# A change to a kernel

A Trainium2 kernel in Tile. Each change is traced through the code before it is run; then its result is given, and at the end why.

## The inputs

From the reference program:

~~~python
D_MODEL = 1024
BATCH = 1
SEQ = 2048
DEPTH = 1
N_META = 16
D_SSD = D_MODEL
SSD_HEAD_DIM = 64
SSD_HEADS = D_SSD // SSD_HEAD_DIM
SSD_GROUPS = 4
SSD_STATE = 128
SSD_CONV_K = 4
SSD_CHUNK = 128
SSD_CONV_DIM = D_SSD + 2 * SSD_GROUPS * SSD_STATE
GLA_HEADS = 4
GLA_DK = D_MODEL // 2
GLA_DV = D_MODEL
GLA_HEAD_K = GLA_DK // GLA_HEADS
GLA_HEAD_V = GLA_DV // GLA_HEADS
GLA_GATE_RANK = 16
GLA_GATE_TEMP = 16.0
GLA_CHUNK = 64
N_BRANCH = 2
D_BRANCH = D_MODEL
IN_WIDTHS = (
    D_SSD,
    SSD_CONV_DIM,
    SSD_HEADS,
    GLA_DK,
    GLA_DK,
    GLA_DV,
    GLA_DV,
    GLA_GATE_RANK,
    N_BRANCH * D_MODEL,
)
N_IN = sum(IN_WIDTHS)
EPS = 1e-6
kernel_name = "hybrid_ssd_gla_gated_merge"
_drawn_inputs = setup_inputs
def setup_inputs(seed: int = 0) -> dict:
    key = jax.random.key(seed)
    ks = jax.random.split(key, 16)
    f32 = jnp.float32
    nrm = jax.random.normal
    x = nrm(ks[0], (BATCH, SEQ, D_MODEL), f32)
    meta_tokens = nrm(ks[1], (N_META, D_MODEL), f32)
    norm_w = 1.0 + 0.02 * nrm(ks[2], (DEPTH, D_MODEL), f32)
    w_in = nrm(ks[3], (DEPTH, D_MODEL, N_IN), f32) * D_MODEL ** -0.5
    conv_w = nrm(ks[4], (DEPTH, SSD_CONV_K, SSD_CONV_DIM), f32) * SSD_CONV_K ** -0.5
    conv_b = 0.02 * nrm(ks[5], (DEPTH, SSD_CONV_DIM), f32)
    dt_init = jnp.exp(jax.random.uniform(ks[6], (DEPTH, SSD_HEADS), f32,
                                         minval=math.log(1e-3), maxval=math.log(1e-1)))
    dt_bias = dt_init + jnp.log(-jnp.expm1(-dt_init))
    a_log = jnp.log(jax.random.uniform(ks[7], (DEPTH, SSD_HEADS), f32, minval=1.0, maxval=16.0))
    d_skip = 1.0 + 0.1 * nrm(ks[8], (DEPTH, SSD_HEADS), f32)
    ssd_norm_w = 1.0 + 0.02 * nrm(ks[9], (DEPTH, D_SSD), f32)
    gla_gate_w2 = nrm(ks[10], (DEPTH, GLA_GATE_RANK, GLA_DK), f32) * GLA_GATE_RANK ** -0.5
    gla_gate_b = 0.5 * nrm(ks[11], (DEPTH, GLA_DK), f32)
    gla_norm_w = 1.0 + 0.02 * nrm(ks[12], (DEPTH, GLA_HEAD_V), f32)
    w_branch = nrm(ks[13], (DEPTH, N_BRANCH, D_BRANCH, D_MODEL), f32) * D_BRANCH ** -0.5
    w_out = nrm(ks[14], (DEPTH, D_MODEL, D_MODEL), f32) * D_MODEL ** -0.5
    final_norm_w = 1.0 + 0.02 * nrm(ks[15], (D_MODEL,), f32)
    return {"x": x, "meta_tokens": meta_tokens, "norm_w": norm_w, "w_in": w_in,
            "conv_w": conv_w, "conv_b": conv_b, "dt_bias": dt_bias, "a_log": a_log,
            "d_skip": d_skip, "ssd_norm_w": ssd_norm_w, "gla_gate_w2": gla_gate_w2,
            "gla_gate_b": gla_gate_b, "gla_norm_w": gla_norm_w, "w_branch": w_branch,
            "w_out": w_out, "final_norm_w": final_norm_w}
def setup_inputs(seed=0):
    import zlib
    import numpy as np
    out = dict(_drawn_inputs(seed))
    spreads = {}
    factors = {'norm_w': 3.013,
     'conv_b': 19.448,
     'ssd_norm_w': 200.0,
     'gla_norm_w': 106.192,
     'final_norm_w': 23.433,
     'd_skip': 62.073}
    for name, (base, spread) in spreads.items():
        noise = np.random.default_rng([zlib.crc32(name.encode()), seed]).standard_normal(out[name].shape)
        drawn = base * np.exp(spread * noise) if base else spread * noise
        out[name] = __import__('jax').numpy.asarray(drawn.astype(out[name].dtype))
    for name, factor in factors.items():
        out[name] = (out[name] * factor).astype(out[name].dtype)
    return out
~~~

## The kernel

This version passes the check below. Parts that the changes do not touch are left out, as marked.

~~~python
from contextlib import ExitStack
import concourse.bass as bass
import concourse.tile as tile
from concourse import mybir
from concourse._compat import with_exitstack
F32 = mybir.dt.float32
F32R = mybir.dt.float32r
BF16 = mybir.dt.bfloat16
U8 = mybir.dt.uint8
AF = mybir.ActivationFunctionType
ALU = mybir.AluOpType
P = 128
D = 1024
KT = 8
META = 16
BLK = 512
NCH = BLK // P
SG = 4
GH = 4
NH = 16
EPS = 1e-6
NWR = 3
NSQ = 5
NT4 = 5
NACT = 8
NC1 = 6
LEVELS = (64, 32, 16, 8, 4, 2)
NMSK = len(LEVELS) + 1
QSCALE = 128.0 ** -0.5
ITEMP = 1.0 / 16.0
T_SSD = 0
T_GLA = 16
T_GATE = 32
@with_exitstack
def trunk_kernel(ctx: ExitStack, tc: tile.TileContext, xm, xmt, w_feat, w_tok, w_zm, w_br, w_o,
                 cf32, cmsk, pvec, fnw, hvec, gw2, out):
    nc = tc.nc
    seq = xm.shape[0] - META
    nblk = seq // BLK
    cnt = [0]
    def mk(pool, shape, dt, tag, **kw):
        cnt[0] += 1
        return pool.tile(shape, dt, tag=tag, name=f"{tag}_{cnt[0]}", **kw)
    base = ctx.enter_context(tc.tile_pool(name="base", bufs=1))
    wdram = ctx.enter_context(tc.tile_pool(name="wdram", bufs=1, space=bass.MemoryType.DRAM))
    dpool = ctx.enter_context(tc.tile_pool(name="dpool", bufs=2, space=bass.MemoryType.DRAM))
    mhalf = base.tile([P, 4], F32, name="mhalf")
    nc.vector.memset(mhalf, -0.5)
    def left(name):
        return wdram.tile([P, BLK], F32, tag=name, name=name, bufs=1)
    u_left = [[left(f"u_{b}_{kt}") for kt in range(KT)] for b in range(nblk)]
    y_left = [[[left(f"y{n}_{b}_{kt}") for kt in range(KT)] for b in range(nblk)] for n in range(2)]
    HB = BLK // 2
    UNIT = 2 * BLK
    nsb = seq // UNIT
    def make_sums(pool, tag, nb, braw, sums, j, c, store):
        cs = slice(c * HB, (c + 1) * HB)
        pair = [mk(pool, [P, 512], F32, tag, bufs=nb).rearrange("p (i c) -> p i c", i=2) for _ in range(2)]
        for r, (k, t) in zip((t[:, i] for t in pair for i in range(2)), ((0, 1), (0, 0), (1, 1), (1, 0))):
            nc.sync.dma_start(r, braw(4 * k + j, t)[:, cs])
        yield
        (b12, b11), (b22, b21) = [(t[:, 0], t[:, 1]) for t in pair]
        for o, x, y in ((b11, b12, b11), (b12, b22, b12), (b22, b22, b11), (b21, b21, b22)):
            nc.gpsimd.tensor_tensor(o, x, y, op=ALU.subtract)
        yield
        for dst, src in zip(sums, pair):
            store.dma_start(dst[j][:, :, cs], src)
    def new_sums(name):
        return [[wdram.tile([P, 2, BLK], F32, tag=f"{name}_t{i}_{j}", name=f"{name}_t{i}_{j}", bufs=1)
                 for j in range(4)] for i in range(2)]
    def braw_u(s):
        return lambda k, t: u_left[2 * s + t][k]
    def braw_y(n, s):
        return lambda k, t: y_left[n][2 * s + t][k]
    def braw_o(k, t):
        return w_o[t, :, k * BLK:(k + 1) * BLK]
    sums = {**{("g", s): (braw_u(s), new_sums(f"gate{s}")) for s in range(nsb)},
            **{("b", n, s): (braw_y(n, s), new_sums(f"br{n}{s}")) for n in range(2) for s in range(nsb)},
            ("o",): (braw_o, new_sums("out"))}
    beside = {(1, 0): ("o",), (1, 4): ("g", 0)}
    late = []
    for s in range(nsb):
        b = 2 * s + 2
        if b < nblk:
            beside.update({(b, 0): ("b", 0, s), (b, 4): ("b", 1, s)})
        else:
            late += [("b", 0, s), ("b", 1, s)]
        if 0 < s:
            beside[b - 1, 0] = ("g", s)
    first = ExitStack()
    upool = first.enter_context(tc.tile_pool(name="upool", bufs=2))
    wpool = first.enter_context(tc.tile_pool(name="wpool", bufs=3))
    bpool = first.enter_context(tc.tile_pool(name="bpool", bufs=1))
    wk = first.enter_context(tc.tile_pool(name="wk", bufs=2))
    sm = first.enter_context(tc.tile_pool(name="sm", bufs=4))
    const = first.enter_context(tc.tile_pool(name="const", bufs=1))
    pj = first.enter_context(tc.tile_pool(name="pj", bufs=3, space=bass.MemoryType.PSUM))
    pt = first.enter_context(tc.tile_pool(name="pt", bufs=3, space=bass.MemoryType.PSUM))
    pc = first.enter_context(tc.tile_pool(name="pc", bufs=2, space=bass.MemoryType.PSUM))
    def bank(pool, tag):
        return mk(pool, [P, 512], F32, tag)
    cst = const.tile([P, 4, P], F32, name="cst")
    ident = cst[:, 0, :]
    tri = cst[:, 1, :]
    tris = cst[:, 2:4, :]
    pv = const.tile([P, 118], F32, name="pv")
    norm_w = pv[:, 0:8]
    conv_w = pv[:, 8:72].rearrange("p (t k) -> p t k", k=4)
    conv_b = pv[:, 72:88]
    ssd_w = pv[:, 88:96]
    gla_w = pv[:, 96:98]
    gate_b = pv[:, 98:102]
    d_skip = pv[:, 102:118]
    ones_r = const.tile([P, P], F32R, name="ones_r")
    ones = ones_r.bitcast(F32)
    ones_t = mk(wk, [P, P], F32, "bt")
    nc.vector.memset(ones_t, 1.0)
    nc.scalar.activation(ones_r, ones_t, AF.Copy)
    s_ssd = const.tile([P, SG, 256], F32, name="s_ssd")
    s_gla = const.tile([P, GH, 256], F32, name="s_gla")
    tails = const.tile([P, 16, 3], F32, name="tails")
    nc.vector.memset(tails, 0.0)
    kept, unsaved = {}, []
    def load_w(key, src):
        n = src.shape[-1]
        hl = mk(wpool, [P, 2, 512], F32R, "whl", bufs=4)[:, :, :n]
        if key in kept:
            nc.sync.dma_start(hl.bitcast(F32), kept[key])
        else:
            save(2)
            raw = mk(wpool, [P, 512], F32, "wr", bufs=NWR)[:, :n]
            nc.sync.dma_start(raw, src)
            nc.scalar.activation(hl[:, 0], raw, AF.Copy)
            nc.gpsimd.tensor_tensor(hl[:, 1], raw, hl[:, 0].bitcast(F32), op=ALU.subtract)
            kept[key] = wdram.tile([P, 2, n], F32, tag="k_" + key, name="k_" + key, bufs=1)
            unsaved.append((kept[key], hl.bitcast(F32)))
        return hl[:, 0], hl[:, 1]
    def save(n):
        while len(unsaved) > n:
            nc.sync.dma_start(*unsaved.pop(0))
    def accum(ps, stat, mov, first, last, **kw):
        (sh, sl), (mh, ml) = stat, mov
        nc.tensor.matmul(ps, sh, mh, start=first, stop=False, **kw)
        nc.tensor.matmul(ps, sh, ml, start=False, stop=False, **kw)
        nc.tensor.matmul(ps, sl, mh, start=False, stop=last, **kw)
    def proj_feat(key, src, segs, moving):
        pss = [bank(pj, "pj") for _ in segs]
        for half in range(2):
            h, lo = load_w(f"{key}_{half}", src[:, half * 512:(half + 1) * 512])
            for k4 in range(4):
                kt = half * 4 + k4
                cs = slice(k4 * P, (k4 + 1) * P)
                for ps, (a, n) in zip(pss, segs):
                    accum(ps[:, :n], (h[:, cs], lo[:, cs]), moving(kt, a, n), kt == 0, kt == KT - 1)
        return pss
    def proj_tok(key, src, u, starts, banks, width=256, per=2, sub=None):
        nq = KT // per
        opened = set()
        for q0 in range(0, nq, 2):
            if q0 == nq // 2:
                yield
            ws = [load_w(f"{key}_{q}", src[:, q * per * width:(q + 1) * per * width]) for q in (q0, q0 + 1)]
            for i, ((bk, ps), a) in enumerate(zip(banks, starts)):
                c0 = sub if sub is not None and i >= NCH else 0
                for k2 in range(2 * per):
                    kt = q0 * per + k2
                    h, lo = ws[k2 // per]
                    cs = slice(k2 % per * width + c0, (k2 % per + 1) * width)
                    accum(ps[:, c0:width], tuple(t[:, kt, a:a + P] for t in u),
                          (h[:, cs], lo[:, cs]), bk not in opened, kt == KT - 1, skip_group_check=True)
                    opened.add(bk)
    def halves_of(pool, tag):
        bks = [bank(pool, tag) for _ in range(2)]
        return bks, [(i // 2, bks[i // 2][:, i % 2 * 256:(i % 2 + 1) * 256]) for i in range(4)]
    def rstd_of(ssq, n, scale):
        r = mk(sm, [P, 4], F32, "rstd")
        nc.vector.tensor_scalar(r[:, :n], ssq, scale, EPS, op0=ALU.mult, op1=ALU.add)
        nc.gpsimd.tensor_tensor(r[:, :n], r[:, :n], mhalf[:, :n], op=ALU.pow)
        return r
    def split(h, lo, src):
        nc.scalar.activation(h, src, AF.Copy)
        nc.vector.tensor_tensor(lo, src, h.bitcast(F32), op=ALU.subtract)
    def u_pair(tt):
        pair = mk(upool, [P, 2, KT * (META + BLK)], F32R, "u")[:, :, :KT * tt]
        return [pair[:, i].rearrange("p (k t) -> p k t", k=KT) for i in range(2)]
    def to_u(b, kt, xk, rbs, m0, uh, ul):
        for ps, a, n in rbs:
            nc.vector.scalar_tensor_tensor(xk[:, a:a + n], xk[:, a:a + n], norm_w[:, kt:kt + 1], ps[:, :n],
                                           op0=ALU.mult, op1=ALU.mult)
        nc.scalar.activation(uh[:, kt, :m0 + BLK], xk, AF.Copy)
        nc.scalar.dma_start(u_left[b][kt], xk[:, m0:])
        nc.vector.tensor_tensor(ul[:, kt, :m0 + BLK], xk, uh[:, kt, :m0 + BLK].bitcast(F32), op=ALU.subtract)
    def first_u():
        tt = META + BLK
        uh, ul = u_pair(tt)
        xs = []
        for kt in range(KT):
            xs.append(mk(wk, [P, META + BLK], F32, "act", bufs=NACT))
            nc.sync.dma_start(xs[kt], xmt[:, kt, :tt])
            if kt == 3:
                nc.sync.dma_start(cst[:, :2], cf32[:, :2])
                nc.sync.dma_start(pv, pvec)
        at = [0] + [META + c * P for c in range(NCH)]
        sums_ps = bank(pt, "pt")
        sq = [mk(wk, [P, 2, META + BLK], F32, "tok4", bufs=NT4) for _ in range(KT // 2)]
        for kt in range(KT):
            t = sq[kt // 2][:, kt % 2]
            if kt % 2:
                nc.vector.tensor_tensor(t, xs[kt], xs[kt], op=ALU.mult)
            else:
                nc.scalar.activation(t, xs[kt], AF.Square)
            for i, a in enumerate(at):
                nc.tensor.matmul(sums_ps[:, 2 * i:2 * i + 2], t[:, a:a + P], ones[:, :2],
                                 start=kt == 0 and i == 0, stop=kt == KT - 1, skip_group_check=True)
        n = len(at)
        r = mk(sm, [P, 5], F32, "rs5", bufs=1)
        nc.vector.tensor_scalar(r, sums_ps[:, :2 * n].rearrange("p (i two) -> p i two", two=2)[:, :, 0], 1.0 / D, EPS,
                                op0=ALU.mult, op1=ALU.add)
        nc.gpsimd.tensor_tensor(r, r, mhalf[:, 0:1].to_broadcast([P, n]), op=ALU.pow)
        rb, rm = bank(pt, "pt"), bank(pt, "pt")
        for c in range(NCH):
            nc.tensor.matmul(rb[:, c * P:(c + 1) * P], r[:, c + 1:c + 2].to_broadcast([P, P]), ident,
                             start=True, stop=True)
        nc.tensor.matmul(rm[:, :META], r[:META, 0:1].to_broadcast([META, P]), ident[:META, :META],
                         start=True, stop=True)
        for kt in range(KT):
            to_u(0, kt, xs[kt], [(rm, 0, META), (rb, META, BLK)], META, uh, ul)
        return uh, ul
    def load_u(b):
        row0 = META + b * BLK
        uh, ul = u_pair(BLK)
        def rows_rstd(r0, n):
            ss = mk(sm, [P, 1], F32, "ss")
            s2 = mk(sm, [P, 2], F32, "ss2")
            for i in range(2):
                xt = mk(wk, [P, META + BLK], F32, "acc")[:, :BLK]
                nc.sync.dma_start(xt, xm[r0:r0 + n, i * BLK:(i + 1) * BLK])
                nc.scalar.activation(xt, xt, AF.Square, accum_out=s2[:, i:i + 1])
            nc.vector.tensor_tensor(ss, s2[:, 0:1], s2[:, 1:2], op=ALU.add)
            r = mk(sm, [P, 1], F32, "rs1")
            nc.vector.tensor_scalar(r[:n], ss[:n], 1.0 / D, EPS, op0=ALU.mult, op1=ALU.add)
            nc.gpsimd.tensor_tensor(r[:n], r[:n], mhalf[:n, 0:1], op=ALU.pow)
            return r
        rs = []
        for c in range(NCH):
            rs.append(rows_rstd(row0 + c * P, P))
            yield
        rb = bank(pt, "pt")
        for c in range(NCH):
            nc.tensor.matmul(rb[:, c * P:(c + 1) * P], rs[c].to_broadcast([P, P]), ident, start=True, stop=True)
        rbc = mk(wk, [P, 3 + META + BLK], F32, "cin")[:, :BLK]
        nc.scalar.activation(rbc, rb, AF.Copy)
        yield
        for kt in range(KT):
            xk = mk(wk, [P, META + BLK], F32, "acc")[:, :BLK]
            nc.sync.dma_start(xk, xmt[:, kt, row0:row0 + BLK])
            to_u(b, kt, xk, [(rbc, 0, BLK)], 0, uh, ul)
            yield
        return uh, ul
    next_u = {}
    def fetch_u(b):
        next_u[b] = yield from load_u(b)
    next_u[0] = first_u()
    nc.sync.dma_start(cst[:, 2:], cf32[:, 2:])
    hv = const.tile([P, 2, NH], F32, name="hv")
    nc.sync.dma_start(hv, hvec)
    hcw = const.tile([P, 16, 4], F32, name="hcw")
    nc.vector.tensor_scalar(hcw, conv_w, 0.5, None, op0=ALU.mult)
    hcb = const.tile([P, 16], F32, name="hcb")
    nc.vector.tensor_scalar(hcb, conv_b, 0.5, None, op0=ALU.mult)
    hsw = const.tile([P, 8], F32, name="hsw")
    nc.vector.tensor_scalar(hsw, ssd_w, 0.5, None, op0=ALU.mult)
    hgw = const.tile([P, 2], F32, name="hgw")
    nc.vector.tensor_scalar(hgw, gla_w, 0.5, None, op0=ALU.mult)
    nega = const.tile([P, NH], F32, name="nega")
    nc.scalar.activation(nega, hv[:, 1], AF.Exp)
    nc.vector.tensor_scalar(nega, nega, -1.0, None, op0=ALU.mult)
    w2r = mk(wk, [P, META + BLK], F32, "acc")[:48, :512]
    for i in range(3):
        nc.sync.dma_start(w2r[16 * i:16 * i + 16, :], gw2)
    w2 = const.tile([48, 512], F32R, name="w2")
    nc.scalar.activation(w2, w2r, AF.Copy)
    nc.vector.tensor_tensor(w2[32:48], w2r[32:48], w2[32:48].bitcast(F32), op=ALU.subtract)
    msk = const.tile([P, NMSK, P], U8, name="msk")
    mstg = mk(wk, [P, D], F32, "tok4", bufs=NT4)[:, :NMSK * P]
    nc.sync.dma_start(mstg, cmsk)
    nc.vector.tensor_copy(msk.rearrange("p l t -> p (l t)"), mstg)
    class Block:
        pass
    def new_block(b, u):
        o = Block()
        o.b, o.u = b, u
        o.m0 = META if b == 0 else 0
        o.tt = o.m0 + BLK
        o.segs_all = [(0, o.tt // 2), (o.tt // 2, o.tt // 2)] if b == 0 else [(0, BLK)]
        o.segs_real = [(o.m0, BLK)]
        o.starts = [o.m0 + c * P for c in range(NCH)]
        o.chunks = ([(0, META)] if o.m0 else []) + [(a, P) for a in o.starts]
        o.ci0 = 1 if o.m0 else 0
        o.nck = len(o.chunks)
        for nm in ("tkd", "tkc", "wde", "ecu", "dec"):
            setattr(o, nm, mk(bpool, [P, 5, NH], F32, nm, bufs=2))
        o.cumd = mk(dpool, [NH, BLK], F32, "cumd")
        o.g_all = mk(bpool, [P, GH, META + BLK], F32, "g_all")
        o.alr = mk(bpool, [P, 5, 48], F32, "alr")
        o.mov = lambda kt, a, n: tuple(t[:, kt, a:a + n] for t in u)
        return o
    def dt_chain(o, psd):
        m0, nck, ci0 = o.m0, o.nck, o.ci0
        tkd, tkc, wde, ecu, dec = o.tkd, o.tkc, o.wde, o.ecu, o.dec
        def t80(tag):
            return mk(sm, [P, 5, NH], F32, tag, bufs=1)[:, :nck]
        x = t80("dx")
        for i in range(nck):
            nc.vector.tensor_tensor(x[:, i], psd[i][:, 256:272], hv[:, 0], op=ALU.add)
            nc.scalar.activation(
                o.alr[:, i].rearrange("p (r c) -> p r c", c=16),
                psd[i][:, 272:288].unsqueeze(1).to_broadcast([P, 3, 16]), AF.Copy)
        e = t80("de")
        nc.scalar.activation(e, x, AF.Abs)
        nc.scalar.activation(e, e, AF.Exp, scale=-1.0)
        w1 = t80("dw")
        nc.vector.tensor_scalar(w1, e, 1.0, None, op0=ALU.add)
        ln = t80("dl")
        nc.scalar.activation(ln, w1, AF.Ln)
        nc.vector.scalar_tensor_tensor(e, w1, 1.0, e, op0=ALU.subtract, op1=ALU.subtract)
        nc.vector.tensor_tensor(ln, ln, e, op=ALU.subtract)
        dt = tkd[:, :nck]
        nc.vector.scalar_tensor_tensor(dt, x, 0.0, ln, op0=ALU.max, op1=ALU.add)
        nc.vector.tensor_tensor(x, dt, nega.unsqueeze(1).to_broadcast([P, nck, NH]), op=ALU.mult)
        yield
        ps = bank(pt, "pt")
        nc.tensor.matmul(ps[:, :nck * NH], tri, x.rearrange("p c h -> p (c h)"), start=True, stop=True)
        nc.vector.tensor_copy(tkc[:, :nck].rearrange("p c h -> p (c h)"), ps[:, :nck * NH])
        ps = bank(pt, "pt")
        if m0:
# ... lines 337 to 353 left out
    def gates(o):
        m0, tt, chunks, g_all = o.m0, o.tt, o.chunks, o.g_all
        ast = mk(wk, [P, META + BLK], F32R, "act", bufs=NACT)[:48, :tt]
        for a, n in ([(0, META), (m0, BLK)] if m0 else [(0, BLK)]):
            ps = bank(pt, "pt")
            for i, (ca, cn) in enumerate(chunks):
# ... lines 360 to 366 left out
        for h2 in range(0, GH, 2):
            gmt = mk(wk, [P, 2, META + BLK], F32, "tok4", bufs=NT4)
            for h in (h2, h2 + 1):
                gm = gmt[:, h % 2, :tt]
                gb = gate_b[:, h:h + 1]
                for i, (a, n) in enumerate(o.segs_all):
                    ps = bank(*((pt, "pt") if i else (pj, "pj")))
                    nc.tensor.matmul(ps[:, :n], w2[:, h * P:(h + 1) * P], ast[:, a:a + n],
                                     start=True, stop=True)
                    nc.vector.tensor_scalar(gm[:, a:a + n], ps[:, :n], gb, 0.0, op0=ALU.add, op1=ALU.min)
                    nc.scalar.activation(g_all[:, h, a:a + n], ps[:, :n], AF.Abs, bias=gb)
            ga = g_all[:, h2:h2 + 2, :tt]
# ... lines 379 to 381 left out
            for h in (h2, h2 + 1):
                nc.vector.tensor_tensor(gmt[:, h % 2, :tt], gmt[:, h % 2, :tt], g_all[:, h, :tt], op=ALU.subtract)
                for a, n in chunks:
                    nc.vector.tensor_tensor_scan(g_all[:, h, a:a + n], ones[:, :n], gmt[:, h % 2, a:a + n], 0.0,
                                                 op0=ALU.mult, op1=ALU.add)
                yield
    def ssd_proj(o, g):
# ... lines 389 to 391 left out
        if g == 0:
            pss = [bank(*pl) for pl in [(pj, "pj")] * 3 + [(pt, "pt")] + ([(pc, "pc")] if m0 else [])]
            yield from proj_tok("zm", w_zm, o.u, o.starts + [0] * o.ci0, list(enumerate(pss)), 288, 1, 256)
            begin(dt_chain(o, pss[NCH:] + pss[:NCH]))
            done = [(ps[:, :256], zs[:, c]) for c, ps in enumerate(pss[:NCH])]
        else:
            pss, places = halves_of(pj, "pj")
            yield from proj_tok(f"z{g}", w_tok[g], o.u, o.starts, places)
            done = [(ps, zs[:, 2 * r:2 * r + 2].rearrange("p c f -> p (c f)")) for r, ps in enumerate(pss)]
        for ps, dst in done:
            nc.scalar.activation(dst, ps, AF.Tanh, scale=0.5)
            nc.vector.scalar_tensor_tensor(dst, dst, 1.0, ps, op0=ALU.add, op1=ALU.mult)
        yield
        for j in range(4):
# ... lines 406 to 415 left out
            for k in range(3):
                nc.vector.scalar_tensor_tensor(acc, cin[:, k:k + tt], hcw[:, ti, k:k + 1], acc,
                                               op0=ALU.mult, op1=ALU.add)
            f = mk(wk, [P, META + BLK], F32, "act", bufs=NACT)
            nc.scalar.activation(f[:, :tt], acc, AF.Tanh)
            nc.vector.scalar_tensor_tensor(f[:, :tt], f[:, :tt], 1.0, acc, op0=ALU.add, op1=ALU.mult)
            feats.append(f)
            yield
        begin(ssd_scan(o, g, feats, zs))
    cbs = {}
    def fetch_cb(o, g, c):
        cbs[g, c] = cb = mk(wk, [P, 4, P], F32, "cb", bufs=3)
        nc.scalar.dma_start(cb, o.cumd[4 * g:4 * g + 4, c * P:(c + 1) * P].unsqueeze(0).to_broadcast([P, 4, P]))
    def ssd_scan(o, g, feats, zs):
# ... lines 430 to 435 left out
        def hb(t, n):
            return t.unsqueeze(2).to_broadcast([n, 4, 64])
# ... lines 438 to 446 left out
        def meta_state():
            ps = bank(pc, "pc")
            nc.tensor.matmul(ps[:, :256], btm[:META], xw[:META].rearrange("p a c -> p (a c)"),
                             start=True, stop=True)
            nc.vector.tensor_copy(s_ssd[:, g], ps[:, :256])
# ... lines 452 to 460 left out
        held = {}
# ... lines 462 to 486 left out
        def after(c):
# ... lines 488 to 497 left out
            nc.gpsimd.tensor_tensor(sv, sv, hb(dec[:, ci, hs], P), op=ALU.mult)
            nc.vector.tensor_tensor(s_ssd[:, g], s_ssd[:, g], pst[:, :256], op=ALU.add)
            yo = mk(wk, [P, 4, 64], F32, "c1", bufs=NC1)
            nc.vector.tensor_tensor(yo, py[:, 256:512].rearrange("p (h c) -> p h c", c=64),
                                    hb(ecu[:, ci, hs], P), op=ALU.mult)
            yof = yo.rearrange("p a c -> p (a c)")
            nc.vector.tensor_tensor(yof, yof, py[:, 0:256], op=ALU.add)
            nc.vector.tensor_tensor(yof, yof, yt[:, c], op=ALU.add)
            nc.vector.tensor_tensor(yt[:, c], yof, zs[:, c], op=ALU.mult)
            jk = mk(wk, [P, 256], BF16, "junk", bufs=1)
# ... lines 508 to 529 left out
    def gla_proj(o, h):
# ... lines 531 to 544 left out
        if m0:
            vm = mk(wk, [P, 256], F32, "c1", bufs=NC1)[:META]
            pv5 = bank(pt, "pt")
            places.append((2, pv5[:, :256]))
        yield from proj_tok(f"v{h}", w_tok[SG + h], o.u, o.starts + [0] * o.ci0, places)
        if m0:
# ... lines 551 to 555 left out
        for j in range(2):
            ps, = proj_feat(f"g{t0 + 2 + j}", w_feat[t0 + 2 + j], o.segs_real, o.mov)
            gg = mk(wk, [P, BLK], F32, "gg", bufs=4)
            nc.scalar.activation(gg, ps, AF.Tanh, scale=0.5)
            nc.vector.scalar_tensor_tensor(gg, gg, 1.0, ps, op0=ALU.add, op1=ALU.mult)
            gs.append(gg)
            yield
        begin(gla_scan(o, h, qs, kf, (vh, vl), vm, gs))
    def gla_scan(o, h, qs, kf, vt, vm, gs):
# ... lines 565 to 590 left out
            def view(t):
                return t.rearrange("p (b two h) -> p b two h", two=2, h=half)
            def view5(t):
                return t.rearrange("p (r o b two h) -> p r o b two h", o=2, b=npc, two=2, h=half)
# ... lines 595 to 607 left out
        def level_out(half):
            kq = kqs.pop(half)
            ps = bank(pc, "pc")
            for r in range(2):
                nc.tensor.matmul(ps[:, r * P:(r + 1) * P], kq[:, 2 * r * P:(2 * r + 1) * P],
                                 kq[:, (2 * r + 1) * P:(2 * r + 2) * P], start=True, stop=True)
            pv2 = ps[:, :256].rearrange("p (r t) -> p r t", t=P)
            if half == 64:
                nc.scalar.activation(xa, pv2, AF.Copy)
            else:
                mi = msk[:, LEVELS.index(half)].unsqueeze(1).to_broadcast([P, 2, P])
                nc.vector.copy_predicated(xa, mi, pv2)
# ... lines 620 to 647 left out
        def halves(t):
            return t.rearrange("p (r o b two) -> p r o b two", o=2, b=P // 2, two=2)
# ... lines 650 to 661 left out
        for src, n, tg, nb in ((pn.rearrange("p r b o -> p (r b o)"), 256, "c1", NC1), (pd, BLK, "sq", NSQ)):
            hl = [mk(wk, [P, n], F32R, tg, bufs=nb) for _ in range(2)]
            split(*hl, src)
            parts.append((hl, n))
        yield
        level_out(2)
        sums_ = []
        for hl, n in parts:
            ps = bank(pt, "pt")
            for i in range(2):
                nc.tensor.matmul(ps[:, :n], ones_r, hl[i], start=i == 0, stop=i == 1)
            sums_.append(ps)
        nc.vector.copy_predicated(xa, msk[:, len(LEVELS)].unsqueeze(1).to_broadcast([P, 2, P]),
                                  sums_[0][:, :256].rearrange("p (r t) -> p r t", t=P))
        att = mk(wk, [P, NCH, P], F32, "sq", bufs=NSQ)
# ... lines 677 to 691 left out
        for c in range(NCH):
# ... lines 693 to 697 left out
            nc.vector.scalar_tensor_tensor(s_gla[:, h], s_gla[:, h], egl[:, c:c + 1], po[:, 256:],
                                           op0=ALU.mult, op1=ALU.add)
            nc.scalar.activation(ot[:, c], po[:, :256], AF.Copy)
            jk = mk(wk, [P, 256], BF16, "junk", bufs=1)
# ... lines 702 to 717 left out
    def begin(gen):
        begun.append(gen)
    def step():
        running.extend(begun)
        begun.clear()
        for gen in list(running):
            if next(gen, running) is running:
                running.remove(gen)
    def beside_unit(key):
        for j in range(4):
            for c in range(2):
                yield from make_sums(wpool, "wr", NWR, *sums[key], j, c, nc.scalar)
                yield
    with tc.manual_schedule(engines={mybir.EngineType.PE, mybir.EngineType.SP}):
        for b in range(nblk):
            o = new_block(b, next_u[b])
            for i in range(SG + GH):
                if (b, i) in beside:
                    begin(beside_unit(beside[b, i]))
                if i == 1:
                    begin(gates(o))
                if i == SG and b + 1 < nblk:
                    begin(fetch_u(b + 1))
                for _ in ssd_proj(o, i) if i < SG else gla_proj(o, i - SG):
                    step()
            save(0)
        while running or begun:
            step()
    first.close()
    second = ctx.enter_context(ExitStack())
    def pool2(name, bufs, **kw):
        return second.enter_context(tc.tile_pool(name=name, bufs=bufs, reuse_waits="tile", **kw))
# ... lines 750 to 759 left out
    m_left = [[wdram.tile([P, 4, BLK], F32, tag=f"m_{b}_{j}", name=f"m_{b}_{j}", bufs=1) for j in range(2)]
              for b in range(nblk)]
    class Stage:
        def __init__(self, name, key, npairs, araw, use):
            self.name, self.npairs, self.araw, self.use = name, npairs, araw, use
            self.braw, self.sums = sums[key]
            self.b, self.braws, self.a, self.ps, self.snap = {}, {}, {}, {}, {}
        def load_b(self, p, j):
            src = {1: lambda j: self.braw(j, 0), 2: lambda j: self.braw(4 + j, 0), 3: lambda j: self.braw(4 + j, 1),
                   4: lambda j: self.sums[1][j][:, 1], 5: lambda j: self.sums[0][j][:, 1],
                   6: lambda j: self.sums[1][j][:, 0], 7: lambda j: self.sums[0][j][:, 0]}[p]
            raw = self.braws[p, j] = mk(rpl, [P, BLK], F32, "br", bufs=5)
            nc.sync.dma_start(raw, src(j))
        def prep_b(self, p, j):
            raw = self.braws[p, j]
            t = mk(bpl, [P, 2, BLK], F32R, f"b{p}")
            nc.scalar.activation(t[:, 0], raw, AF.Copy)
            nc.vector.tensor_tensor(t[:, 1], raw, t[:, 0].bitcast(F32), op=ALU.subtract)
            self.b[p, j] = t
        def load_a(self, n):
            def raw(i, j):
                t = mk(rpl, [P, 4, P], F32, "ar", bufs=8)
                nc.sync.dma_start(t, self.araw(n, i, j))
                return t
            a11, a21, a22, a12 = raw(0, 0), raw(1, 0), raw(1, 1), raw(0, 1)
            s1, s2, s4 = [mk(rpl, [P, 4, P], F32, "as", bufs=6) for _ in range(3)]
            nc.gpsimd.tensor_tensor(s1, a21, a22, op=ALU.add)
            nc.gpsimd.tensor_tensor(s2, s1, a11, op=ALU.subtract)
            nc.gpsimd.tensor_tensor(a21, a11, a21, op=ALU.subtract)
            nc.gpsimd.tensor_tensor(s4, a12, s2, op=ALU.subtract)
            self.a[n] = {1: a11, 2: a12, 3: s4, 4: a22, 5: s1, 6: s2, 7: a21}
        def prep_a(self, n, p):
            src = self.a[n][p]
            t = mk(apl, [P, 2, 4, P], F32R, "a")
            nc.scalar.activation(t[:, 0], src, AF.Copy)
            nc.vector.tensor_tensor(t[:, 1], src, t[:, 0].bitcast(F32), op=ALU.subtract)
            self.a[n][p] = t
        def product(self, n, p):
            key, pool = {1: ("a", pa), 6: ("a", pa), 5: ("a", pa), 3: ("a", pa), 2: ("c", pc2),
                         7: ("b", pb), 4: ("b", pb)}[p]
            if p in (1, 2, 7):
                self.ps[n, key] = bank(pool, "ps" + key)
            ps = self.ps[n, key]
            a = self.a[n][p]
            for j in range(4):
                bt = self.b[p, j]
                accum(ps, (a[:, 0, j], a[:, 1, j]), (bt[:, 0], bt[:, 1]), p in (1, 2, 7) and j == 0, j == 3,
                      skip_group_check=True)
            if p in (1, 6, 5):
# ... lines 809 to 819 left out
    def io():
        return mk(opl, [P, BLK], F32, "io", bufs=8)
    def total(ps, snap):
        if snap is None:
            return ps
        nc.vector.tensor_tensor(snap, snap, ps, op=ALU.add)
        return snap
    def gate_stage(s):
        def use(n, i, t, ps, snap):
            x = total(ps, snap)
            th = io() if snap is None else snap
            nc.scalar.activation(th, x, AF.Tanh, scale=0.5)
            nc.sync.dma_start(g_left[2 * s + t][2 * n + i], th)
        return Stage(f"gate{s}", ("g", s), 8,
                     lambda n, i, j: w_feat[T_GATE + 2 * n + i, :, j * BLK:(j + 1) * BLK].rearrange(
                         "p (k c) -> p k c", c=P), use)
    def branch_stage(s, nb):
        def use(n, i, t, ps, snap):
# ... lines 838 to 840 left out
            x = total(ps, snap)
            nc.vector.scalar_tensor_tensor(th, th, 1.0, x, op0=ALU.add, op1=ALU.mult)
            if nb == 0:
                nc.sync.dma_start(p_left[b][d], th)
            else:
                part = io()
                nc.sync.dma_start(part, p_left[b][d])
                nc.vector.tensor_tensor(part, part, th, op=ALU.add)
                nc.sync.dma_start(m_left[b][d // 4][:, d % 4], part)
        return Stage(f"br{nb}{s}", ("b", nb, s), 4,
                     lambda n, i, j: w_br[nb * 8 + 2 * n + i, :, j * BLK:(j + 1) * BLK].rearrange(
                         "p (k c) -> p k c", c=P), use)
    def out_stage():
        fns, res, ssq = [], {}, {}
        def use(n, i, t, ps, snap):
# ... lines 856 to 858 left out
            x = total(ps, snap)
            nc.vector.scalar_tensor_tensor(r, x, 0.5, r, op0=ALU.mult, op1=ALU.add)
            if (n, i) not in ssq:
                ssq[n, i] = mk(spl, [P, 2], F32, "ssf")
            jk = mk(spl, [P, BLK], BF16, "junk", bufs=1)
            nc.scalar.activation(jk, r, AF.Square, accum_out=ssq[n, i][:, t:t + 1])
            if (n, i, 1 - t) in res:
                while len(fns) < 2:
                    fns.append(mk(rpl, [P, BLK], F32, "br", bufs=5))
                    nc.sync.dma_start(fns[-1], fnw[:, (len(fns) - 1) * BLK:len(fns) * BLK].to_broadcast([P, BLK]))
                q = ssq[n, i]
                nc.vector.tensor_tensor(q[:, 0:1], q[:, 0:1], q[:, 1:2], op=ALU.add)
                nc.vector.tensor_scalar(q[:, 0:1], q[:, 0:1], 1.0 / D, EPS, op0=ALU.mult, op1=ALU.add)
                nc.gpsimd.tensor_tensor(q[:, 0:1], q[:, 0:1], mhalf[:, 0:1], op=ALU.pow)
                for hf in range(2):
# ... lines 874 to 880 left out
    for s in range(nsb):
        stages += [gate_stage(s), branch_stage(s, 0), branch_stage(s, 1)]
    stages.append(out_stage())
    PS = (1, 2, 6, 7, 5, 3, 4)
    order, begins = [], []
    for st in stages:
        begins.append(len(order))
        for n in range(0, st.npairs, 2):
            order += [(st, n + i, p) for p in PS for i in range(2)]
    AHEAD, LOAD = 5, 9
    todo = {}
    def at(pos, fn):
        pos = max(pos, -1)
        todo.setdefault(int(pos // 1), []).append((pos, len(todo), fn))
    for i, (st, n, p) in enumerate(order):
        if p == 1:
            at(i - LOAD + (n % 2), lambda st=st, n=n: st.load_a(n))
    for si, st in enumerate(stages):
        for q in range(28):
            p, j = PS[q // 4], q % 4
            pos = begins[si] - 12 + 0.8 * q if si else -0.99 + 0.2 * (q // 4) if q < 16 else 2 * (q // 4 - 4)
            at(pos - (4 if si else 0.1), lambda st=st, p=p, j=j: st.load_b(p, j))
            at(pos, lambda st=st, p=p, j=j: st.prep_b(p, j))
    for i, (st, n, p) in enumerate(order):
        at(i - AHEAD if i >= AHEAD else -0.95 + 0.1 * i, lambda st=st, n=n, p=p: st.prep_a(n, p))
    i = 14
    for key in late:
        for j in range(4):
            for c in range(2):
                gen = make_sums(opl, "io", 8, *sums[key], j, c, nc.sync)
                for k in range(3):
                    at(i + 2 * k, lambda gen=gen: next(gen, None))
                i += 9
    def run(i):
        for _, _, fn in sorted(todo.get(i, []), key=lambda e: e[0]):
            fn()
    run(-1)
# ... lines 918 to 926 left out
    def tiles(w, width):
        n = w.shape[1] // width
        t = w.reshape(KT, P, n, width).transpose(2, 1, 0, 3)
        return np.ascontiguousarray(t.reshape(n, P, KT * width))
    o_z, o_xs, o_b, o_c, o_dt = 0, 1024, 2048, 2560, 3072
    o_q, o_k, o_v, o_g, o_a, o_m = 3088, 3600, 4112, 5136, 6160, 6176
    def cols(o, n):
        return w_in[:, o:o + n]
# ... lines 935 to 958 left out
    def pcol(v):
        return v.reshape(-1, P).T
    cw = np.asarray(inputs["conv_w"])[0]
    cb = np.asarray(inputs["conv_b"])[0]
# ... lines 963 to 977 left out
def kernel(**inputs):
# ... lines 979 to 983 left out
    for name, a in _layout(inputs).items():
        a = _np.ascontiguousarray(a)
        arrays[f"in_{name}"] = a
        args.append(nc.dram_tensor(f"in_{name}", a.shape, mybir.dt.from_np(a.dtype), kind="ExternalInput").ap())
    shape = inputs["x"].shape
    args.append(nc.dram_tensor("out_h", shape[1:], F32, kind="ExternalOutput").ap())
    with tile.TileContext(nc, schedule_with_timeline_sim=True) as tc:
        trunk_kernel(tc, *args)
    r = _run(nc, [arrays], core_ids=[0])
    return r.results[0]["out_h"].reshape(shape)
~~~

## The check

Each version is built for the chip and then run in the instruction-level simulator with its race detector on. The run must end, and the outputs must be finite and agree with the reference within bounds. A version can fail by a data race, a semaphore race, a deadlock, NaN or inf, wrong values, a read of memory that it has not written, or a refusal by the build. The simulator fills memory that was never written with NaN and refuses most reads of bytes that still belong to an earlier tile. Tile gives a tile its slot at its first write; tiles of one tag take their slots in the order in which the code first writes them, while other ready work may be reordered; a deadlock over slots is found when the kernel is built. The race detector takes semaphore waits and drains, with what follows from them, as order. Queue order serves between TensorE's matmuls and transposes, except in the row-tile case below; on another engine it does not order a compute instruction's write after an earlier compute instruction's read, whatever the distance. It also counts as data races, when nothing orders them, two engines on one PSUM bank and 32-partition quadrant, reads included; two matmuls from different row tiles of one tiling mode into one bank and quadrant; and two Pool instructions in which different Q7 cores both read or both write the same 16 partitions, the cores being counted from each operand's start partition. A wait on an engine's compute instruction covers its earlier compute instructions. Most reads of SBUF or PSUM bytes last written under another tensor's name are refused, padding included.

## Change 1, to the kernel above

~~~diff
--- before.py
+++ after.py
@@ -121,10 +121,12 @@
     tails = const.tile([P, 16, 3], F32, name="tails")
     nc.vector.memset(tails, 0.0)
     kept, unsaved = {}, []
+    seen = set()
     def load_w(key, src):
         n = src.shape[-1]
         hl = mk(wpool, [P, 2, 512], F32R, "whl", bufs=4)[:, :, :n]
         if key in kept:
+            save(max(0, len(unsaved) - 1))
             nc.sync.dma_start(hl.bitcast(F32), kept[key])
         else:
             save(2)
@@ -132,8 +134,11 @@
             nc.sync.dma_start(raw, src)
             nc.scalar.activation(hl[:, 0], raw, AF.Copy)
             nc.gpsimd.tensor_tensor(hl[:, 1], raw, hl[:, 0].bitcast(F32), op=ALU.subtract)
-            kept[key] = wdram.tile([P, 2, n], F32, tag="k_" + key, name="k_" + key, bufs=1)
-            unsaved.append((kept[key], hl.bitcast(F32)))
+            if key.startswith("zm") and key not in seen:
+                seen.add(key)
+            else:
+                kept[key] = wdram.tile([P, 2, n], F32, tag="k_" + key, name="k_" + key, bufs=1)
+                unsaved.append((kept[key], hl.bitcast(F32)))
         return hl[:, 0], hl[:, 1]
     def save(n):
         while len(unsaved) > n:
~~~

### Trace

1. Hunks in order.
 - A `seen` set is added; it is Python only.
 - The kept branch of `load_w` gains `save(max(0, len(unsaved) - 1))`. This can put one store on SP before the load into a `whl` slot.
 - For keys starting with `zm`, the first visit only marks the key. The second visit makes the `k_zm_q` DRAM tile and queues the store. So `zm_0`..`zm_7` are raw loads in block 0 and again in block 1, and are kept from block 2 on. Tags touched: `whl` (4 slots), `wr` (3 slots), `k_zm_*`.

2. Block 0. `proj_tok("zm", ..., 288, 1, 256)` has `nq` = 8, so 8 calls. Each runs `save(2)` on an empty list, then loads raw, then ACT and Pool write `hl`. Nothing is appended. The matmuls read `hl[:, 0]` and `hl[:, 1]` in SBUF, so they do not need the DRAM copy. Other keys append as before, with at most 3 pending, and `save(0)` empties the list at the block's end.

3. Block 1, `zm` stores against the `whl` slots. Pending lists: after zm_2 [0,1,2]; zm_3 saves 0, leaving [1,2,3]; zm_4 saves 1; zm_5 saves 2; zm_6 saves 3; zm_7 saves 4, leaving [5,6,7]. Tile zm_4 needs the slot of zm_0, whose store was issued before the raw load of zm_3. Tile zm_7 needs zm_3, whose store came before the raw load of zm_6. Every needed store is earlier in SP order.

4. Can the kept loads after zm_7 deadlock on an unissued store? This is what the new `save` line covers. Call 8 has length 3, so it runs `save(2)`: the store of zm_5 goes out, then the load into zm_4's slot (stored at zm_7). Call 9 stores zm_6 and reuses zm_5's slot. Call 10 stores zm_7 and reuses zm_6's slot. Call 11 runs `save(0)` on an empty list and reuses zm_7's slot, already stored. Closed by `save(max(0, len(unsaved) - 1))`.

5. Does a DMA load overwrite a slot whose store is still in flight? The Trainium skill's DMA page says that only the completion semaphore orders two DMAs. The store is an accessor of the old tile, so its release carries that wait.

6. Does `wr` now have two users in block 1? Yes: `beside[(1, 0)]` is `("o",)`, and `make_sums(wpool, "wr", NWR, ...)` takes two of the three slots. In `proj_tok` the yield comes at `q0 == 4`, if no earlier hidden yield started the unit. The `wr` order is then r0 r1 r2 r3 p0 p1 r4 r5 r6 r7. r5 may need p0's slot and r6 may need p1's. Both pair tiles are released only by `store.dma_start(dst[j][:, :, cs], src)`, which is traced after r7.

7. Is that a cycle? SP is in program order and stops at r5. The p0 store is on ACT (`nc.scalar`), and the four subtractions are on Pool. Only PE and SP are in `manual_schedule`, so both may be scheduled ahead of the hl writes of r5, which are not ready. Their inputs are the four SP loads of `w_o`, issued before r4. Their output is a fresh `wdram` tile. Nothing in that chain needs a later SP or PE instruction, so r5 proceeds. A hidden yield that moves the pair changes positions only: a pair's loads are issued together and its chain stays free of SP and PE. One pair takes two slots, and the next pair's loads come after its stores are traced.

8. Do p2 and p3 after r7 close a cycle? They may need the slots of r5 and r6, which are released once hl 5 and 6 are written. Those need the matmuls and stores of zm_1 and zm_2, all earlier. PE coupling: the raw load of zm_k waits for hl k-3, hence for the matmuls of tile k-7. The old direct load waited for tile k-4, so the new wait on PE is weaker. First writes of `whl` keep code order: tile 7 by ACT after r7, then tile 8 by SP.

9. Block 2 reads `kept["zm_q"]`. All eight stores were issued by call 10 of block 1, and `save(0)` closes the block as well. The tile has shape [P, 2, 288], all written through `hl` sliced to `:n`, so no byte is unwritten. RAW through the DRAM tile is tracked.

10. Values. The second raw load uses the same `src`, rounding and subtraction, so hl equals the stored copy. Each added instruction has the operand forms of block 0. Space is unchanged: same tags and `bufs`.

11. Parts of `ssd_proj`, `dt_chain` and `gla_proj` are left out; nothing rests on them beyond the yield positions.

12. Weighing: no fault found. The riskiest new access is the block 1 raw load into a `wr` slot held by a `make_sums` pair. It is closed by the pair's Pool and ACT work lying outside `engines={mybir.EngineType.PE, mybir.EngineType.SP}`. A slot deadlock there remains the main doubt. The forecast is a pass.

Verdict before the run: it passes the check (chance of passing: 85 in 100).

### Result

The version passed the check. It also gave the right result on a Trainium2 chip.

## Why change 1 passed

A near version deadlocked:

~~~text
DeadlockException: Deadlock detected!
Tile cb_978_6162 (needed by I-6163, InstDMACopy from kernel.py::432) is waiting for a slot of tag 'cb' of pool 'wk' (bufs=3); all of that tag's slots are held by cb_929_5876, cb_942_5980, cb_958_6061.
Tile whl_920_5794 (needed by I-5795, InstDMACopy from kernel.py::129) is waiting for a slot of tag 'whl' of pool 'wpool' (bufs=4); all of that tag's slots are held by whl_835_5329, whl_837_5360, whl_839_5367, whl_919_5792.
Tile cin_991_6233 (needed by I-6235, InstActivation from kernel.py::414) is waiting for a slot of tag 'cin' of pool 'wk' (bufs=2); all of that tag's slots are held by cin_954_6040, cin_971_6132.
[cut]
~~~

From that version to this one:

~~~diff
--- before.py
+++ after.py
@@ -127,4 +127,5 @@
         hl = mk(wpool, [P, 2, 512], F32R, "whl", bufs=4)[:, :, :n]
         if key in kept:
+            save(max(0, len(unsaved) - 1))
             nc.sync.dma_start(hl.bitcast(F32), kept[key])
         else:
~~~

The weak point is the change from fresh to kept weights inside one block. In block 1 the second visit to `zm_0`..`zm_7` appends eight stores. `save(2)` before each append leaves those of `zm_5`, `zm_6` and `zm_7` pending. Every later key of that block is kept, and the next `save(0)` stands at the block's end.

A `whl` slot is free only after its tile's store. SP keeps program order under `manual_schedule`, and `whl` has `bufs=4`. The first kept load takes the slot of `zm_4`, which is already stored. The other three slots stay held while the stores of `zm_5`, `zm_6` and `zm_7` are pending. The `proj_feat` calls that follow can pass their kept tiles through the one slot left, one after another. A `proj_tok` pair cannot: its matmuls alternate between both tiles of `ws`, so both must be loaded. `save(max(0, len(unsaved) - 1))` issues the store of `zm_5` before the first kept load, `zm_6` before the second and `zm_7` before the third, so none is pending when the next `proj_tok` pair is loaded.

Without the line, the message shows `whl_920_5794` waiting while `whl_835_5329`, `whl_837_5360`, `whl_839_5367` and `whl_919_5792` hold the slots. The first three names are two counts apart, as raw loads are that make a `whl` and a `wr` tile each, and fit the unsaved `zm_5`, `zm_6` and `zm_7`; their stores sit behind the waiting load on SP. `whl_919` and `whl_920` are consecutive but 80 counts after `whl_839`, so they are not the first kept tiles; they are likely the first pair of the next `proj_tok`, that of `z1`. The `cb` and `cin` entries are likely followers. The rule comes from the code and the message. The kernel before the change stored everything in block 0 and emptied the list there, so it never mixed the two.

The trace in hindsight. The forecast was right. Step 4 decided it: its stores for calls 8, 9 and 10 recount correctly, and the near version's message shows the deadlock that it says the new `save` closes. Its fixed pairing of each kept load with one `zm` slot is not borne out: by that pairing the near version would stop at the second kept load, while the gap from `whl_839` to `whl_919` shows that it stopped later.

Step 8 is false where it says "The raw load of zm_k waits for hl k-3, hence for the matmuls of tile k-7". By step 6's own order, r4 likely takes the slot of r3, so it waits for hl k-1 and tile k-5; r5 and r6 may wait for p0 and p1. The waits on PE remain weaker than k-4, so the conclusion stands.

Step 12 ranks the `wr` sharing as riskiest, while the demonstrated weak place is step 4's. The pass settles the `wr` doubt of steps 6 and 7, whose yield position leaned on left-out lines.

To carry over. When a change makes some tiles of a slot-limited tag queue deferred stores and later tiles of the same block reuse their slots without the draining call, count the stores still pending at the switch and check that each is issued on the in-order queue before the load that needs its slot.
